# A change to a kernel

A Trainium2 kernel in Tile. Each change is traced through the code before it is run; then its result is given, and at the end why.

## The inputs

From the reference program:

~~~python
D_MODEL = 1024
BATCH = 1
SEQ = 512
DEPTH = 2
MEM_LEN = 256
D_FF = 2816
CONV_CH = 256
CONV_W = 31
SC_CH = 256
SC_W = 3
N_HEADS = 8
HEAD_DIM = 64
ATT_W = N_HEADS * HEAD_DIM
IDX_HEADS = 4
IDX_DIM = 64
TOPK_MAX = 256
Q_BLOCK = 128
ROPE_THETA = 10000.0
XA_HEADS = 4
XA_DIM = D_MODEL // XA_HEADS
MIX_W = CONV_CH + SC_CH + ATT_W
SPLIT_SIZES = (CONV_CH, CONV_CH,
               SC_CH, SC_CH, SC_CH,
               ATT_W, ATT_W, ATT_W,
               IDX_HEADS * IDX_DIM, IDX_DIM, IDX_HEADS)
N_IN = sum(SPLIT_SIZES)
SPLIT_POINTS = tuple(int(v) for v in np.cumsum(SPLIT_SIZES)[:-1])
IDX_SCALE = (IDX_HEADS ** -0.5) * (IDX_DIM ** -0.5)
EPS = 1e-6
MLA_HEADS = 4
MLA_NOPE = 128
MLA_ROPE = 64
MLA_V = 128
MLA_Q_RANK = 384
MLA_KV_RANK = 256
MLA_ROPE_BASE = 10000.0
GLA_HEADS = 4
GLA_DK = 32
GLA_DV = 64
GLA_GATE_RANK = 16
GLA_GATE_NORM = 16.0
GLA_CHUNK = 64
RET_HEADS = 4
RET_DK = 32
RET_DV = 64
RET_CHUNK = 64
RET_ROPE_BASE = 10000.0
D_IN = sum(IN_SIZES)
def setup_inputs(seed=0):
    out = dict(first_inputs(seed))
    for name, value in second_inputs(seed + 1).items():
        if name != "x":
            out[name + "_2"] = value
    return out
def setup_inputs(seed=0):
    import zlib
    import numpy as np
    out = dict(_drawn_inputs(seed))
    spreads = {}
    factors = {'ffn1_norm': 3.982,
     'conf_ln_g': 4.667,
     'conf_ln_b': 3.669,
     'xa_norm': 8.0,
     'mem_norm': 8.0,
     'ffn2_norm': 3.561,
     'final_norm': 3.674,
     'mla_q_norm_2': 6.896,
     'mla_out_norm_2': 9.217,
     'gla_b_gate_2': 8.0,
     'gla_out_norm_2': 21.883,
     'ret_out_norm_2': 33.301,
     'ffn_norm_2': 3.228,
     'ffn_conv_b_2': 4.66,
     'final_norm_2': 21.581}
    for name, (base, spread) in spreads.items():
        noise = np.random.default_rng([zlib.crc32(name.encode()), seed]).standard_normal(out[name].shape)
        drawn = base * np.exp(spread * noise) if base else spread * noise
        out[name] = __import__('jax').numpy.asarray(drawn.astype(out[name].dtype))
    for name, factor in factors.items():
        out[name] = (out[name] * factor).astype(out[name].dtype)
    return out
~~~

## The kernel

This version passes the check below. Parts that the changes do not touch are left out, as marked.

~~~python
from contextlib import ExitStack
from fractions import Fraction
import numpy as np
import concourse.bass as bass
from concourse import mybir
F32 = mybir.dt.float32
F32R = mybir.dt.float32r
I32 = mybir.dt.int32
AF = mybir.ActivationFunctionType
ALU = mybir.AluOpType
P = 128
D, F, S, M = 1024, 2816, 512, 256
# ... lines 13 to 19 left out
LAG = 8.0
# ... lines 21 to 27 left out
def _feat(w, kt=None):
# ... lines 29 to 36 left out
def prep(inp):
# ... lines 38 to 57 left out
    for l in range(DEPTH):
        w = a["w_in"][l]
        head = np.concatenate([w[:, first], np.zeros((D, P - 68), w.dtype)], 1)
        w1.append(_feat(np.concatenate([head, w[:, order]], 1)))
        wv1.append(_tok(w[:, v], 512, 2))
# ... lines 63 to 70 left out
    cq, ckv, kr, gq, gk, gv, gl, gg, rq, rk, rv, rg = [np.arange(off[i], off[i + 1]) for i in range(12)]
    order = np.concatenate([gq, gk, rq, rk, cq, ckv, gg, rg])
# ... lines 73 to 77 left out
    for l in range(DEPTH):
        w = a["w_in_2"][l]
        head = np.concatenate([w[:, first], np.zeros((D, P - 80), w.dtype)], 1)
        w2.append(_feat(np.concatenate([head, w[:, order]], 1)))
        wv2.append(_tok(w[:, np.concatenate([gv, rv])], 512, 2))
        uq.append(_feat(a["mla_w_uq_2"][l][:, np.concatenate([nope, rope])]))
        ukv.append(_feat(a["mla_w_ukv_2"][l][:, kn]))
        uv.append(_tok(a["mla_w_ukv_2"][l][:, kn + 128], 512, 2))
    o["w_in2"], o["w_v2"] = np.stack(w2), np.stack(wv2)
    o["uq"], o["ukv"], o["uv"] = np.stack(uq), np.stack(ukv), np.stack(uv)
    o["w_out2"] = np.stack([_feat(a["w_out_2"][l]) for l in range(DEPTH)])
    o["gla_w"] = np.ascontiguousarray(a["gla_w_gate_2"])
    c = []
    for l in range(DEPTH):
        for n in ("ffn1_norm", "mix_norm", "xa_norm", "mem_norm", "ffn2_norm"):
            c.append(_cols(a[n][l]))
        for t in range(2):
            c.append(a["conf_dw"][l][:, t * P:(t + 1) * P].T)
        c += [_cols(a["conf_dw_b"][l]), _cols(a["conf_ln_g"][l]), _cols(a["conf_ln_b"][l])]
        for t in range(2):
            c.append(a["sc_dw"][l][:, t * P:(t + 1) * P].T)
    c.append(_cols(a["final_norm"]))
    for l in range(DEPTH):
        for n in ("attn_norm", "mla_q_norm", "mla_kv_norm", "mla_out_norm", "gla_b_gate", "gla_out_norm",
                  "ret_out_norm", "ffn_norm"):
            c.append(_cols(a[n + "_2"][l]))
        for t in range(FT):
            c.append(a["ffn_conv_w_2"][l][:, t * P:(t + 1) * P].T)
        c.append(_cols(a["ffn_conv_b_2"][l]))
    c.append(_cols(a["final_norm_2"]))
# ... lines 108 to 111 left out
def consts():
# ... lines 113 to 127 left out
    cm, sm = np.cos(ang), np.sin(ang) * sgn[:, None]
# ... lines 129 to 136 left out
    kd = np.exp(lg[h4][None, :] * (127.0 - r)[:, None])
    cd = np.exp(lg[h4] * 128.0)[:, None]
    bd = (h4[:, None] == (np.arange(256) // 64)[None, :]).astype(f)
    sc = 32.0 ** -0.5
    o["tab"] = np.stack([cm, sm, cr, sr]).astype(f)
    o["c2"] = np.concatenate([dt * sc, qd, kd * sc, cd, bd, half], 1).astype(f)
    lv = []
    for l in range(7):
        s = 1 << l
        i = np.arange(64)
        lv.append((r[:, None] // (2 * s) == (i // s)[None, :]) & (r[:, None] % (2 * s) < s))
    o["lv"] = np.concatenate(lv, 1).astype(np.int32)
    return o
def drain(*gens):
    for g in gens:
        for _ in g:
            pass
# ... lines 154 to 159 left out
def chain(*gens):
    for g in gens:
        yield from g
class Build:
    def __init__(self, tc, ctx, A, dbg):
        self.tc, self.nc, self.A, self.dbg = tc, tc.nc, A, dbg
        nc = tc.nc
        self.cp = ctx.enter_context(tc.tile_pool(name="cp", bufs=1))
# ... lines 168 to 184 left out
        self.one = self.cp.tile([P, P], F32, name="one")
        nc.gpsimd.memset(self.one, 1.0)
# ... lines 187 to 192 left out
    def weave(self, lead, total, *sides, lag=LAG):
        self.done, spent = 0.0, [0.0] * len(sides)
        self.log, self.pin, self.lag = [], None, lag
        for c in lead:
            self.done += c
            self.aside = True
            for i, (g, need) in enumerate(sides):
                while g is not None and spent[i] < need * self.done / total:
                    n = next(g, None)
                    if n is None:
                        break
                    spent[i] += n
            self.aside = False
        self.log = []
    def mm(self, *a, **k):
        i = self.nc.tensor.matmul(*a, **k).ins
        if self.aside:
            self.log.append((self.done, i.name))
        elif self.log:
            while self.log and self.log[0][0] <= self.done - self.lag:
# ... lines 213 to 216 left out
    def constants2(self, pool):
        nc, A = self.nc, self.A
# ... lines 219 to 223 left out
        at = 0
        for n, w in (("dt", 512), ("qd", 128), ("kd", 128), ("cd", 1), ("bd", 256), ("half", 2)):
            setattr(self, n, k2[:, at:at + w])
            at += w
# ... lines 228 to 234 left out
    def wload(self, src, kt, cols=P):
        nc = self.nc
        n = kt * cols
# ... lines 238 to 255 left out
    def proj(self, out, src, xs):
        kt = len(xs)
        k = 0
        while k < kt:
            c = min(8, kt - k)
            if kt - k > 8:
                c = -(-(kt - k) // -(-(kt - k) // 8))
            hi, lo = self.wload(src[:, k:k + c], c)
            for j in range(c):
                xh, xl = xs[k + j]
                self.mm3(out, hi[:, j], lo[:, j], xh, xl, k + j == 0, k + j == kt - 1)
                yield 0.65 * out.shape[-1] / S
            k += c
    def proj_tok(self, outs, src, xs, cols):
        mm = self.mm
        g, _, ks, _ = src.shape
# ... lines 272 to 284 left out
    def split(self, t, g=None, to=None):
        nc = self.nc
        h, l = to or self.operand()
        if g is None:
            nc.scalar.activation(h, t, AF.Copy)
            self.last = nc.vector.tensor_tensor(l, t, h.bitcast(F32), op=ALU.subtract)
        else:
            nc.scalar.activation(h, t, AF.Copy, scale=g)
            self.last = nc.vector.scalar_tensor_tensor(l, t, g, h.bitcast(F32), op0=ALU.mult, op1=ALU.subtract)
        return h, l
    def squares(self, tiles, n=S, scale=None):
        nc = self.nc
        acc = self.sp.tile([P, S], F32, name="acc")[:, :n]
        for k, t in enumerate(tiles):
            c = 1.0 if scale is None else scale[:, k:k + 1]
            if k == 0:
                nc.scalar.activation(acc, t, AF.Square, scale=c)
            else:
                sq = self.sp.tile([P, S], F32, name="sq")[:, :n]
                nc.scalar.activation(sq, t, AF.Square, scale=c)
                nc.gpsimd.tensor_tensor(acc, acc, sq, op=ALU.add)
        return acc
# ... lines 307 to 309 left out
    def parts(self, r):
        h, l = [self.sp.tile([P, 32], F32R, name="part", bufs=4)[:, :r.shape[-1]] for _ in range(2)]
# ... lines 312 to 314 left out
    def means(self, accs, by=None):
        by = self.one[:, 0:1] if by is None else by
# ... lines 317 to 326 left out
    def rsqrt(self, v, out):
# ... lines 328 to 330 left out
        for _ in range(3):
# ... lines 332 to 334 left out
    def rstd(self, accs, d, eps, pool=None, name="tiny", by=None):
        pm = self.means(accs, by)
        n = pm.shape[-1]
        v, r = self.tiny(n), self.tiny(n, pool, name)
        self.nc.vector.tensor_scalar(v, pm, 1.0 / d, eps, op0=ALU.mult, op1=ALU.add)
        self.rsqrt(v, r)
        return r
# ... lines 342 to 348 left out
    def wide(self, r, pool=None, name="rstd"):
        n = r.shape[-1] * P
        o = (pool or self.sp).tile([P, n], F32, name=name)
        self.nc.scalar.activation(o, self.spread(r), AF.Copy)
        return o
# ... lines 354 to 362 left out
    def attend(self, sm, jobs, cost, depth=2):
        nc = self.nc
        def first(j):
# ... lines 366 to 368 left out
            p = sm.tile([P, S], F32, name="p", bufs=depth)[:, :w]
            mx = sm.tile([P, 1], F32, name="mx", bufs=depth + 4)
            sums = sm.tile([P, 1], F32, name="sums", bufs=depth + 4)
# ... lines 372 to 374 left out
            ph = sm.tile([P, S], F32R, name="ph", bufs=depth + 1)[:, :w]
            return self.split(p, sums, to=(ph, sm.tile([P, S], F32R, name="pl", bufs=depth + 1)[:, :w]))
        def turned(i, j, p):
# ... lines 378 to 382 left out
            pT = sm.tile([P, S], F32, name="pT", bufs=2)[:, :w]
# ... lines 384 to 388 left out
        def values(j, pT):
            nkb = j["w"] // P
            for m, o in enumerate(j["outs"]()):
                for kb in range(nkb):
                    self.mm(o, j["v"](kb, m), pT[:, kb * P:(kb + 1) * P], start=kb == 0, stop=kb == nkb - 1)
            late = j["done"]()
            if late is not None:
                more.append(late)
        one, two, more = [], [], []
        def step():
            more[:] = [g for g in more if next(g, None) is not None]
            if len(two) > 0:
                values(*two.pop(0))
            if len(one) > depth or (one and i is None):
                k, j, p = one.pop(0)
                two.append((j, turned(k, j, p)))
        for i, j in enumerate(jobs):
            one.append((i, j, first(j)))
# ... lines 407 to 409 left out
        while one or two or more:
# ... lines 411 to 416 left out
    def ffn(self, xs, rs, gu, dn, conv=None, half=True, mid=None):
        nc = self.nc
        with ExitStack() as c:
# ... lines 420 to 422 left out
            for m in range(FT):
                pg, pu = self.ps(), self.ps()
                drain(self.proj(pg, gu[m, 0], xs))
                if m == 0:
                    rs = rs()
                drain(self.proj(pu, gu[m, 1], xs))
# ... lines 429 to 442 left out
                nc.scalar.activation(t1, t1, AF.Silu)
# ... lines 444 to 447 left out
                hs.append(self.split(t2, to=(h, l)))
                if mid is not None and m == 3:
                    with self.tc.issue_after(self.last.ins):
                        mid()
            for m in range(KT):
                py = self.ps()
                drain(self.proj(py, dn[m], hs))
# ... lines 455 to 458 left out
    def norm(self, g, eps=1e-6, tok=None):
        xs = [self.split(self.x[k], g[:, k:k + 1]) for k in range(KT)]
        if tok is None:
            return xs, lambda: self.wide(self.rstd([self.squares(self.x)], D, eps))
        r = self.rstd([self.squares(self.x)], D, eps, tok, "rtok")
        return xs, self.wide(r), r
    def finish(self, g, out, eps=1e-6):
        nc = self.nc
        x = self.x
        acc = self.squares(x[:-1])
# ... lines 469 to 471 left out
        for i in range(ST):
            for t in (acc, sq):
                self.mm(pm[:, i:i + 1], t[:, i * P:(i + 1) * P], self.one[:, 0:1], start=t is acc, stop=t is sq)
# ... lines 475 to 478 left out
        with self.tc.tile_pool(name="fin", bufs=1) as fp:
# ... lines 480 to 490 left out
    def two_norms(self, gf, ga, pool, eps=1e-6):
# ... lines 492 to 495 left out
        xs = [self.split(x[k], gg[:, k:k + 1]) for k in range(KT)]
        a1, a2 = [self.sp.tile([P, S], F32, name="acc") for _ in range(2)]
# ... lines 498 to 510 left out
        def late():
            r = self.wide(r1)
# ... lines 513 to 515 left out
        return xs, self.wide(rtok), rtok, late()
    def proj_group(self, src, xs, fn, g):
        kt = len(xs)
        for n in range(0, src.shape[0], g):
            hi, lo = self.wload(src[n:n + g], g * kt)
            for i in range(g):
                out = self.ps()
                for j, (xh, xl) in enumerate(xs):
                    self.mm3(out, hi[:, i * kt + j], lo[:, i * kt + j], xh, xl, j == 0, j == kt - 1)
                    yield 0.65
                fn(n + i, out)
    def add_proj(self, src, ys, k0):
        def add(m, py):
            self.nc.vector.tensor_tensor(self.x[m], py, self.x[m], op=ALU.add)
        return self.proj_group(src[:, :, k0:k0 + len(ys)], ys, add, 2)
    def trig(self):
        nc, A = self.nc, self.A
        pi = self.sp.tile([P, S], I32, name="sq")
        nc.gpsimd.dma_start(pi, A["pos"].to_broadcast([P, S]))
        r, k = [self.sp.tile([P, S], F32, name="acc") for _ in range(2)]
# ... lines 536 to 543 left out
        for i in range(6):
            u = Fraction(2) ** (-5 - 8 * i)
            q = (rest // u) * u
            parts.append(float(q))
# ... lines 548 to 575 left out
    def mem_stats(self, rp):
        nc, A = self.nc, self.A
# ... lines 578 to 587 left out
        self.mrt = self.rstd([acc], D, 1e-6, self.cp, "mrt")
        self.mrs = self.wide(self.mrt, self.cp, "mrs")
    def mixer1(self, l, g, conf, sc, gmem, rp, kvp):
        nc, A = self.nc, self.A
        dw, dwb, lng, lnb = conf
        with ExitStack() as c:
            mp = c.enter_context(self.tc.tile_pool(name="mix", bufs=1))
# ... lines 595 to 598 left out
            s4 = lambda: mp.tile([P, S], F32, name="s4", bufs=5)
            xs, rs, rtok = self.norm(g, tok=mp)
            W = A["w_in1"][l]
            cosr = mp.tile([P, S], F32, name="cosr")
            sinr = mp.tile([P, S], F32, name="sinr")
# ... lines 604 to 607 left out
            drain(self.proj(p0, W[0], xs))
            nc.vector.tensor_tensor(wr[64:96], p0[64:96], rs[64:96], op=ALU.mult)
            self.rope(tmp, p0, cosr, sinr, [ki[0:64], ki[64:128]], rows=64)
            wtok = mp.tile([P, 16], F32, name="wtok")
# ... lines 612 to 617 left out
            for t in range(2):
                pq = self.ps()
                drain(self.proj(pq, W[1 + t], xs))
                o = s4()
                self.rope(tmp, pq, cosr, sinr, [o])
                qi.append(o)
            sco = [None]
            for b in range(1, 4):
                w = (b + 1) * P
                sb = mp.tile([P, w], F32, name=f"sco{b}")
# ... lines 628 to 642 left out
                sco.append(sb)
            def topk(*blocks):
                for b in blocks:
                    m8 = mp.tile([P, 8], F32, name=f"m8{b}")
                    for _ in range(TOPK // 8):
# ... lines 648 to 652 left out
            for t in range(2):
                pv, pg = self.ps(), self.ps()
                drain(self.proj(pv, W[3 + t], xs))
                drain(self.proj(pg, W[5 + t], xs))
                sg = tmp()
                h = mp.tile([P, S + 30], F32, name=f"ha{t}")
# ... lines 659 to 663 left out
                ha.append(h)
            ya, yb, kk, qq = [], [], [], []
            vt = [mp.tile([P, S], F32, name=f"v{t}") for t in range(4)]
            def conv():
                acc = []
                for t in range(2):
                    ya.append(s4())
                    acc.append(s4())
# ... lines 672 to 693 left out
            def heads():
                for lst, o0, nm in ((kk, 7, "k"), (qq, 11, "q")):
                    for t in range(4):
                        pp = self.ps()
                        yield from self.proj(pp, W[o0 + t], xs)
                        o = mp.tile([P, S], F32, name=f"{nm}{t}")
                        self.rope(tmp, pp, cosr, sinr, [o])
                        lst.append(o)
                pv = [self.ps() for _ in range(4)]
                yield from self.proj_tok(pv, A["w_v1"][l, 0], xs, 512)
                for t in range(4):
                    nc.scalar.activation(vt[t], pv[t], AF.Copy, scale=rtok[:, t:t + 1])
            def short():
                for t in range(2):
                    pc, ph = self.ps(), self.ps()
                    yield from self.proj(pc, W[15 + t], xs)
                    yield from self.proj(ph, W[17 + t], xs)
# ... lines 711 to 720 left out
                    yield from self.proj(pb, W[19 + t], xs)
                    bt = mp.tile([P, S], F32, name=f"bt{t}")
                    nc.vector.tensor_tensor(bt, pb, rs, op=ALU.mult)
                    nc.vector.tensor_tensor(bt, bt, cv, op=ALU.mult)
                    yb.append(bt)
            cv = conv()
            top, top3 = topk(1, 2), topk(3)
            self.weave(chain(heads(), short()), 93, (top, 24), (cv, 63), (top3, 2))
            drain(top, cv)
            c1.close()
            sm = c.enter_context(self.tc.tile_pool(name="mixs", bufs=2))
            yc = [self.operand() for _ in range(4)]
            jobs = []
            po = {}
            def job(qb, h):
# ... lines 736 to 744 left out
                def done():
                    if h % 2:
                        o = po[qb, hp]
                        self.split(o, to=(yc[hp][0][:, cs], yc[hp][1][:, cs]))
                return dict(w=w, scores=scores, scale=0.125, mask=sco[qb] if qb else self.caus[:, 384:],
                            v=lambda kb, m: vt[kb][:, h * 64:(h + 1) * 64], outs=outs, done=done)
            kT = kvp.tile([P, KT, M], F32, name="kT")
            vm = kvp.tile([P, MT, D], F32, name="vm")
            att = lambda qbs: self.attend(sm, [job(qb, h) for qb in qbs for h in range(8)], lambda j: j["w"] / P)
            def swish():
                pm = self.ps(S, "b")
                for t in range(2):
                    self.mm(pm, self.one, ya[t], start=t == 0, stop=t == 1)
                for t in range(2):
                    nc.vector.scalar_tensor_tensor(ya[t], pm, -1.0 / 256, ya[t], op0=ALU.mult, op1=ALU.add)
                sq = self.squares(ya)
                yield 3.0
                r = self.parts(self.rstd([sq], 256, 1e-5))
                yield 3.0
                r = self.spread(r)
                for t in range(2):
                    nc.vector.tensor_tensor(ya[t], ya[t], r, op=ALU.mult)
                    nc.scalar.activation(ya[t], ya[t], AF.Silu, bias=lnb[:, t:t + 1], scale=lng[:, t:t + 1])
                yab.extend(self.split(y) for y in ya + yb)
                yield 3.0
            yab = []
            att1, ln = att((0, 1, 2)), swish()
            self.weave(self.mem_kv(l, gmem, rp, mp, kT, vm), 42, (att1, 44), (ln, 20), (top3, 20))
            drain(ln, top3)
            att2 = chain(att1, att((3,)))
            self.weave(self.add_proj(A["w_out1"][l], yab, 0), 21, (att2, 36))
            drain(att2)
            for _ in self.add_proj(A["w_out1"][l], yc, 4):
                pass
        return kT, vm
    def mem_kv(self, l, g, rp, mp, kT, vm):
        nc, A = self.nc, self.A
        ms = []
        for k in range(KT):
            t = rp.tile([P, M], F32, name="mraw", bufs=1)
            nc.sync.dma_start(t, A["memT"][k * P:(k + 1) * P])
            h = mp.tile([P, M], F32R, name="mh", bufs=KT)
            lo = mp.tile([P, M], F32R, name="ml", bufs=KT)
            ms.append(self.split(t, g[:, k:k + 1], to=(h, lo)))
        for n in range(KT):
            pk = self.ps(M)
            yield from self.proj(pk, A["xa_k"][l, n], ms)
            nc.vector.tensor_tensor(kT[:, n], pk, self.mrs, op=ALU.mult)
        for n in range(2):
            pv = [self.ps() for _ in range(MT)]
            yield from self.proj_tok(pv, A["xa_v"][l, n], ms, 512)
            for t in range(MT):
                nc.scalar.activation(vm[:, t, n * 512:(n + 1) * 512], pv[t], AF.Copy, scale=self.mrt[:, t:t + 1])
    def cross(self, l, g, kT, vm):
        nc, A = self.nc, self.A
        with ExitStack() as c:
            qp = c.enter_context(self.tc.tile_pool(name="xq", bufs=1))
            tp = c.enter_context(self.tc.tile_pool(name="xt", bufs=6))
            sm = c.enter_context(self.tc.tile_pool(name="xs", bufs=2))
# ... lines 804 to 807 left out
            def queries(n0, n1):
                for n in range(n0, n1):
                    pq = self.ps()
                    yield from self.proj(pq, A["xa_q"][l, n], xs)
                    t = qp.tile([P, S], F32, name=f"xq{n}")
                    nc.vector.tensor_tensor(t, pq, rs, op=ALU.mult)
                    q.append(t)
            ys = [None] * 8
            yp = c.enter_context(self.tc.tile_pool(name="xy", bufs=1))
            def job(h, qb):
                cs = slice(qb * P, (qb + 1) * P)
                if qb == 0:
                    for m in range(2):
                        ys[2 * h + m] = (yp.tile([P, S], F32R, name=f"yh{2 * h + m}"),
                                         yp.tile([P, S], F32R, name=f"yl{2 * h + m}"))
                po = []
                def scores(ps):
                    for j in range(2):
                        self.mm(ps, q[2 * h + j][:, cs], kT[:, 2 * h + j], start=j == 0, stop=j == 1)
                def outs():
                    t = self.ps(256) if qb % 2 else self.po.tile([P, 512], F32, name="po")
                    po.extend([t[:, :P], t[:, P:2 * P]])
                    return po
                def done():
                    for m in range(2):
                        y = ys[2 * h + m]
                        self.split(po[m], to=(y[0][:, cs], y[1][:, cs]))
                return dict(w=M, scores=scores, scale=0.0625, mask=self.caus[:, :M],
                            v=lambda kb, m: vm[:, kb, h * 256 + m * P:h * 256 + (m + 1) * P], outs=outs, done=done)
            drain(queries(0, 2))
            att = self.attend(sm, [job(h, qb) for h in range(4) for qb in range(4)], lambda j: 1.0)
            self.weave(queries(2, 8), 31.2, (att, 11))
            self.weave(self.add_proj(A["xa_o"][l], ys[:4], 0), 21, (att, 4))
            drain(att)
            drain(self.add_proj(A["xa_o"][l], ys[4:], 4))
    def linear(self, sm, mp, at, qe, kd, vt, v0, dec, res, nm):
# ... lines 844 to 853 stand in the diff
                self.mm(pu[:, 256 * (c - c0):256 * (c - c0 + 1)], kt[:, c], vt[c][:, v0:v0 + 256],
                        start=True, stop=True)
            nc.vector.tensor_tensor(u[:, c0:c0 + n], pu.rearrange("p (c v) -> p c v", v=256),
                                    self.bd[:, None].to_broadcast([P, n, 256]), op=ALU.mult)
# ... lines 858 to 864 stand in the diff
            po = self.ps(2 * P, "b").rearrange("p (i t) -> p i t", t=P)
            for i in range(2):
                if c:
                    self.mm(po[:, i], u[:, c - 1, i * P:(i + 1) * P], qe[:, cs], start=True, stop=False,
                            skip_group_check=True)
                for s in range(2):
                    h = 2 * i + s
                    self.mm(po[64 * s:64 * s + 64, i], vt[c][:, v0 + 64 * h:v0 + 64 * h + 64], a[:, h],
                            start=c == 0, stop=True, skip_group_check=True)
# ... lines 874 to 880 stand in the diff
            for i in range(2):
                t = self.sp.tile([P, S], F32, name="acc" if i else "sq")
                nc.scalar.activation(t, o[:, i], AF.Square)
                sq.append(t)
            yield 1.0
        rs = self.parts(self.rstd(sq, 64, 1e-6, by=self.half))
        yield 4.0
        for k, (o, g, gate, out, at) in enumerate(ins):
            for i in range(2):
                rp = self.ps(S, "b")
                rb = [self.sp.tile([P, S], F32, name="sq").bitcast(F32R) for _ in range(2)]
                for t, u in zip(rb, rs):
                    c0 = 16 * k + 8 * i
                    nc.vector.tensor_copy(t.rearrange("p (c e) -> p c e", e=64),
                                          u[:, c0:c0 + 8][:, :, None].to_broadcast([P, 8, 64]))
                yield 1.5
# ... lines 897 to 905 stand in the diff
        gqn, gkvn, gmo, gb, ggo, gro = par
        ys = [None] * 8
        ch = lambda t: t.rearrange("p (c t) -> p c t", t=P)
        with ExitStack() as cx:
            op = cx.enter_context(self.tc.tile_pool(name="m2", bufs=1))
            W = A["w_in2"][l]
            lat = lambda: op.tile([P, S], F32, name="lat", bufs=10)
            kr = op.tile([P, S], F32, name="kr")
# ... lines 914 to 919 stand in the diff
                yield from self.proj(p, W[n], xs)
                fn(p, out)
                return out
            with ExitStack() as ci:
                mp = ci.enter_context(self.tc.tile_pool(name="m2i", bufs=1))
                tp = ci.enter_context(self.tc.tile_pool(name="m2t", bufs=6))
                sm = ci.enter_context(self.tc.tile_pool(name="m2s", bufs=2))
                tmp = lambda: tp.tile([P, S + 2], F32, name="t")[:, :S]
                new = lambda nm, *w: mp.tile([P, *(w or (S,))], F32, name=nm)
                def tables(i, by):
                    cos, sin = tmp(), tmp()
                    nc.sync.dma_start(cos, A["tab"][i])
                    nc.sync.dma_start(sin, A["tab"][i + 1])
# ... lines 933 to 940 stand in the diff
                drain(self.proj(p0, W[0], xs))
                nc.vector.tensor_tensor(gl[64:96], p0[64:96], rs[64:96], op=ALU.mult)
                self.rope(tmp, p0, cos, sin, [kr[0:64], kr[64:128]], rows=64)
                gq = get(one(1, early[:, 0], lambda p, o: nc.vector.scalar_tensor_tensor(
                    o, p, 32.0 ** -0.5, rs, op0=ALU.mult, op1=ALU.mult)))
                wg = new("wg", P)
                nc.sync.dma_start(wg[64:80], A["gla_w"][l])
                pz = self.ps(S, "b")
                self.mm(pz, wg[64:80], gl[64:80], start=True, stop=True)
                z, e = tmp(), tmp()
                nc.vector.tensor_scalar(z, pz, gb, None, op0=ALU.add)
                nc.vector.scalar_tensor_tensor(e, z, -1.0, z, op0=ALU.mult, op1=ALU.min)
                nc.scalar.activation(e, e, AF.Exp)
                nc.scalar.activation(e, e, AF.Ln, bias=self.one[:, 0:1])
                nc.vector.scalar_tensor_tensor(z, z, 0.0, e, op0=ALU.min, op1=ALU.subtract)
                b = new("b")
                for c in range(4):
# ... lines 958 to 968 stand in the diff
                    for t in range(2):
                        ckv.append((yield from one(8 + t, lat(), mul)))
                def heads():
# ... lines 972 to 996 stand in the diff
                            trig.extend(tables(0, rq1))
                        o = lat()
                        if t < 4:
                            nc.vector.tensor_tensor(o, p, rq1, op=ALU.mult)
                            qn.append(o)
                        else:
                            self.rope(tmp, p, *trig, [o])
                            qr.append(o)
                    def key(t, p):
                        o = lat()
                        nc.vector.tensor_tensor(o, p, rkv, op=ALU.mult)
                        kn.append(o)
                    yield from self.proj_group(A["uq"][l], qs, query, 2)
                    rkv = self.wide(rkt)
                    yield from self.proj_group(A["ukv"][l], kvs, key, 4)
                    pv = [self.ps() for _ in range(4)]
                    yield from self.proj_tok(pv, A["uv"][l, 0], kvs, 512)
                    for t in range(4):
                        nc.scalar.activation(mv[t], pv[t], AF.Copy, scale=rkt[:, t:t + 1])
                def retention():
                    nc.gpsimd.tensor_tensor(ch(rqd), ch(rq), self.qd[:, None].to_broadcast([P, 4, P]), op=ALU.mult)
                    def at(c):
                        cs = slice(c * P, (c + 1) * P)
                        a = tmp()
                        for h in range(4):
                            hs = slice(32 * h, 32 * h + 32)
                            pt = self.ps(P, "b")
                            self.mm(pt, rk[hs, cs], rq[hs, cs], start=True, stop=True)
                            nc.vector.tensor_tensor(a[:, h * P:(h + 1) * P], pt, self.dt[:, h * P:(h + 1) * P],
                                                    op=ALU.mult)
                            yield 0.4
                        return ch(a)
                    def kd(t):
                        pt = self.ps(3 * P, "b").rearrange("p (c t) -> p c t", t=P)
# ... lines 1031 to 1037 stand in the diff
                def gated():
                    qk = tmp()
                    nc.gpsimd.tensor_tensor(qk, gq, gk, op=ALU.mult)
                    def ready(lv):
                        s = 1 << lv
                        nb = S // (2 * s)
                        two = lambda t: t.rearrange("p (n t) -> p n t", t=2 * s)
                        d = tmp()
                        lo_, hi_ = two(b)[:, :, :s], two(b)[:, :, s:]
                        cm = two(b)[:, :, s - 1:s].to_broadcast([P, nb, s])
                        nc.vector.tensor_tensor(two(d)[:, :, :s], cm, lo_, op=ALU.subtract)
                        nc.vector.tensor_tensor(two(d)[:, :, s:], hi_, cm, op=ALU.subtract)
                        nc.scalar.activation(d, d, AF.Exp, scale=0.0625)
                        lk, lq = tmp(), lq4[lv % 2]
                        for h in range(4):
                            hs = slice(32 * h, 32 * h + 32)
                            r4 = lambda t: t[hs].rearrange("p (c n t) -> p c n t", c=4, t=2 * s)[:, :, :, s:]
                            nc.gpsimd.tensor_tensor(lq[hs, :, h].rearrange("p c (n t) -> p c n t", t=s), r4(gq),
                                                    r4(d), op=ALU.mult)
                        nc.vector.tensor_tensor(lk, gk, d, op=ALU.mult)
                        return lk
                    lks = [ready(0)]
                    yield 8.0
                    pd = self.ps(16, "b")
                    for c in range(4):
                        self.mm(pd[:, 4 * c:4 * c + 4], qk[:, c * P:(c + 1) * P], self.bd[:, 0:256:64],
                                start=True, stop=True)
                    ad = sm.tile([P, 16], F32, name="ad")
# ... lines 1066 to 1071 left out
                    for lv in range(7):
                        s = 1 << lv
                        if lv < 6:
                            lks.append(ready(lv + 1))
                        mk = self.lv[:, None, 64 * lv:64 * lv + 64].to_broadcast([P, 4, 64])
                        for c in range(4):
                            cs = slice(c * P, (c + 1) * P)
                            pt = self.ps(256, "b")
                            self.mm(pt, lks[lv][:, cs], lq4[lv % 2][:, c].rearrange("p h t -> p (h t)"),
                                    start=True, stop=True)
                            nc.vector.copy_predicated(
                                al[:, :, c].rearrange("p h (n t) -> p h n t", t=2 * s)[:, :, :, s:],
                                mk.rearrange("p h (n t) -> p h n t", t=s),
                                pt.rearrange("p (h n t) -> p h n t", h=4, t=s))
                            yield 1.0
                    ex, dl = tmp(), tmp()
                    nc.scalar.activation(ex, b, AF.Exp, scale=0.0625)
                    nc.vector.tensor_copy(ends, ch(ex)[:, :, P - 1])
                    nc.gpsimd.tensor_tensor(gqd, gq, ex, op=ALU.mult)
                    nc.vector.tensor_tensor(ch(dl), ch(b)[:, :, P - 1:].to_broadcast([P, 4, P]), ch(b),
                                            op=ALU.subtract)
                    nc.scalar.activation(dl, dl, AF.Exp, scale=0.0625)
                    nc.gpsimd.tensor_tensor(kdl, gk, dl, op=ALU.mult)
                def gated_out():
                    def at(c):
                        return al[:, :, c]
                        yield
                    def kd(t):
                        pt = self.ps(3 * P, "b").rearrange("p (c t) -> p c t", t=P)
# ... lines 1101 to 1118 stand in the diff
                sq = self.squares([o])
                yield 1
                r = self.parts(self.rstd([sq], 128, 1e-6))
                yield 1
                r = self.spread(r)
                nc.vector.tensor_tensor(o, o, r, op=ALU.mult)
                ys[h] = self.split(o, gmo[:, h:h + 1])
            def job(h, qb):
                r0 = 64 * (h % 2)
                w = (qb + 1) * P
                cs = slice(qb * P, w)
                po = []
                def scores(ps):
                    self.mm(ps, qn[h][:, cs], kn[h][:, :w], start=True, stop=False, skip_group_check=True)
                    self.mm(ps, qr[h // 2][r0:r0 + 64, cs], kr[r0:r0 + 64, :w], start=False, stop=True,
                                     skip_group_check=True)
                def outs():
                    po.append(self.ps(P))
                    return po
                def done():
                    if qb == 0:
                        os[h] = sm.tile([P, S], F32, name="o")
                    o = os[h]
                    nc.scalar.activation(o[:, cs], po[0], AF.Copy)
                    if qb == 3:
                        return norm(h, o)
# ... lines 1145 to 1151 stand in the diff
    nc = tc.nc
    with ExitStack() as ctx:
        B = Build(tc, ctx, A, dbg)
        x = B.x
        c1 = ExitStack()
        rp = c1.enter_context(tc.tile_pool(name="rope", bufs=1))
        B.cos = rp.tile([P, S], F32, name="cos")
        B.sin = rp.tile([P, S], F32, name="sin")
        def tables():
            B.constants()
            B.trig()
            B.mem_stats(rp)
        for l in range(DEPTH):
            g1, gm, gx, gmem, g2 = [B.take(8) for _ in range(5)]
            dw, dwb, lng, lnb, sc = B.take(62), B.take(2), B.take(2), B.take(2), B.take(6)
            xs, rs = B.norm(g1)
            B.ffn(xs, rs, A["ffn1_gu"][l], A["ffn1_d"][l], mid=tables if l == 0 else None)
            B.probe(f"a{l}", x)
            with tc.tile_pool(name="kv", bufs=1) as kvp:
                kT, vm = B.mixer1(l, gm, (dw, dwb, lng, lnb), sc, gmem, rp, kvp)
                B.probe(f"b{l}", x)
                B.cross(l, gx, kT, vm)
                B.probe(f"c{l}", x)
            xs, rs = B.norm(g2)
            if l == DEPTH - 1:
                c1.close()
                B.constants2(ctx.enter_context(tc.tile_pool(name="c2", bufs=1)))
# ... lines 1179 to 1181 left out
        for l in range(DEPTH):
            ga, gqn, gkvn, gmo, gb, ggo, gro, gn = [B.take(n) for n in (8, 3, 2, 4, 1, 2, 2, 8)]
            cw, cb = B.take(66), B.take(22)
            late = iter(())
            if l == 0:
                xs, rs, rtok, late = B.two_norms(gf, ga, B.c2)
            else:
                xs, rs, rtok = B.norm(ga, tok=B.c2)
            B.mixer2(l, xs, rs, rtok, (gqn, gkvn, gmo, gb, ggo, gro), late)
# ... lines 1191 to 1196 left out
def kernel(**inputs):
    import concourse.bacc as _bacc
    import concourse.tile as _tile
    from concourse.bass_utils import run_bass_kernel_spmd as _run
    arrays = {f"in_{n}_dram": np.ascontiguousarray(v) for n, v in prep(inputs).items()}
    nc = _bacc.Bacc("TRN2", target_bir_lowering=False, num_devices=1)
    A = {n[3:-5]: nc.dram_tensor(n, v.shape, mybir.dt.from_np(v.dtype), kind="ExternalInput").ap()
         for n, v in arrays.items()}
# ... lines 1205 to 1209 left out
~~~

## The check

Each version is built for the chip and then run in the instruction-level simulator with its race detector on. The run must end, and the outputs must be finite and agree with the reference within bounds. A version can fail by a data race, a semaphore race, a deadlock, NaN or inf, wrong values, a read of memory that it has not written, or a refusal by the build. The simulator fills memory that was never written with NaN and refuses most reads of bytes that still belong to an earlier tile. Tile gives a tile its slot at its first write; tiles of one tag take their slots in the order in which the code first writes them, while other ready work may be reordered; a deadlock over slots is found when the kernel is built.

## Change 1, to the kernel above

~~~diff
--- before.py
+++ after.py
@@ -844,10 +844,11 @@
         nc = self.nc
         o = mp.tile([P, 2, S], F32, name="lo" + nm)
         res.append(o)
-        kt = sm.tile([P, 3, P], F32, name="kt" + nm, bufs=1)
+        a = yield from at(0)
+        kt = sm.tile([P, 3, P], F32, name="kt", bufs=1)
         kd(kt)
         yield 3.0
-        u = sm.tile([P, 3, 256], F32, name="u" + nm, bufs=1)
+        u = sm.tile([P, 3, 256], F32, name="u", bufs=1)
         for c0, n in ((0, 2), (2, 1)):
             pu = self.ps(256 * n, "b")
             for c in range(c0, c0 + n):
@@ -858,7 +859,6 @@
             yield 1.5
         for c in (1, 2):
             nc.vector.scalar_tensor_tensor(u[:, c], u[:, c - 1], dec(c), u[:, c], op0=ALU.mult, op1=ALU.add)
-        a = yield from at(0)
         for c in range(4):
             cs = slice(c * P, (c + 1) * P)
             ahead = (yield from at(c + 1)) if c < 3 else None
@@ -874,7 +874,7 @@
             nc.scalar.activation(o[:, :, cs], po, AF.Copy)
             a = ahead
             yield 1.5
-    def heads_out(self, ins):
+    def heads_out(self, ins, room):
         nc = self.nc
         sq = []
         for o, _, _, _, _ in ins:
@@ -897,9 +897,9 @@
                 for c in range(ST):
                     self.turn(rp[:, c * P:(c + 1) * P], *[t[:, c * P:(c + 1) * P] for t in rb])
                 nc.vector.tensor_tensor(o[:, i], o[:, i], rp, op=ALU.mult)
-                nc.vector.scalar_tensor_tensor(o[:, i], o[:, i], g[:, i:i + 1], gate[:, i], op0=ALU.mult,
+                nc.vector.scalar_tensor_tensor(o[:, i], o[:, i], g[:, i:i + 1], gate()[:, i], op0=ALU.mult,
                                                op1=ALU.mult)
-                out[at + i] = self.split(o[:, i])
+                out[at + i] = self.split(o[:, i], to=room())
                 yield 0.5
     def mixer2(self, l, xs, rs, rtok, par, late=()):
         nc, A = self.nc, self.A
@@ -914,6 +914,7 @@
             m4 = op.tile([P, 4, S], F32, name="m4")
             mv = [m4[:, t] for t in range(4)]
             qn, qr, kn = [], [], []
+            gate, ro, go = {}, [], []
             mul = lambda p, o: nc.vector.tensor_tensor(o, p, rs, op=ALU.mult)
             def one(n, out, fn):
                 p = self.ps()
@@ -933,8 +934,13 @@
                     nc.vector.tensor_tensor(cos, cos, by, op=ALU.mult)
                     nc.vector.tensor_tensor(sin, sin, by, op=ALU.mult)
                     return cos, sin
-                early = new("early", 6, S)
-                nc.gpsimd.memset(early[:, 2:], 0.0)
+                early = new("early", 2, S)
+                pair = lambda: mp.tile([P, 2, S], F32, name="pair", bufs=5)
+                lq4 = []
+                for _ in range(2):
+                    t = pair()
+                    nc.gpsimd.memset(t, 0.0)
+                    lq4.append(t.rearrange("p a (c h t) -> p (a c) h t", c=2, h=4))
                 cos, sin = tables(0, rs)
                 gl = tmp()
                 p0 = self.ps()
@@ -958,11 +964,10 @@
                     cs = slice(c * P, (c + 1) * P)
                     nc.vector.tensor_tensor_scan(b[:, cs], self.one, z[:, cs], 0.0, op0=ALU.mult, op1=ALU.add)
                 gk = get(one(2, early[:, 1], mul))
-                lq4 = [early[:, i:i + 2].rearrange("p a (c h t) -> p (a c) h t", c=2, h=4) for i in (2, 4)]
                 tr = new("tri", 3, S)
                 rq, rk, rqd = tr[:, 0], tr[:, 1], tr[:, 2]
                 vt = [new(f"v{t}") for t in range(4)]
-                cq, ckv, gate, low_rank = [], [], {}, []
+                cq, ckv = [], []
                 def low():
                     for t in range(3):
                         cq.append((yield from one(5 + t, lat(), mul)))
@@ -972,25 +977,18 @@
                     cosr, sinr = tables(2, rs)
                     for n, o in ((3, rq), (4, rk)):
                         yield from one(n, o, lambda p, o: self.rope(tmp, p, cosr, sinr, [o]))
+                def values():
                     pv = [self.ps() for _ in range(4)]
                     yield from self.proj_tok(pv, A["w_v2"][l, 0], xs, 512)
                     for t in range(4):
                         nc.scalar.activation(vt[t], pv[t], AF.Copy, scale=rtok[:, t:t + 1])
-                def gates():
-                    for i in (1, 0):
-                        gt = new(f"gate{i}", 2, S)
-                        for t in range(2):
-                            yield from one(10 + 2 * i + t, gt[:, t], mul)
-                            if i and t:
-                                rkt = self.rstd([akv], 256, 1e-6, sm, "rkt")
-                                rq1 = self.wide(self.rstd([aq], 384, 1e-6))
-                                low_rank.extend((rkt, rq1))
-                        nc.scalar.activation(gt, gt, AF.Silu)
-                        gate[i] = gt
                 def up():
-                    rkt, rq1 = low_rank
-                    qs = [self.split(cq[t], gqn[:, t:t + 1]) for t in range(3)]
-                    kvs = [self.split(ckv[t], gkvn[:, t:t + 1]) for t in range(2)]
+                    aq, akv = self.squares(cq), self.squares(ckv)
+                    rkt = self.rstd([akv], 256, 1e-6, sm, "rkt")
+                    rq1 = self.wide(self.rstd([aq], 384, 1e-6))
+                    halves = lambda t: (t[:, 0].bitcast(F32R), t[:, 1].bitcast(F32R))
+                    qs = [self.split(cq[t], gqn[:, t:t + 1], to=halves(pair())) for t in range(3)]
+                    kvs = [self.split(ckv[t], gkvn[:, t:t + 1], to=halves(pair())) for t in range(2)]
                     trig = []
                     def query(t, p):
                         if t == 3:
@@ -1031,7 +1029,7 @@
                         for c in range(3):
                             self.mm(pt[:, c], rk[:, c * P:(c + 1) * P], self.ident, start=True, stop=True)
                         nc.vector.tensor_tensor(t, pt, self.kd[:, None].to_broadcast([P, 3, P]), op=ALU.mult)
-                    yield from self.linear(sm, mp, at, rqd, kd, vt, 256, lambda c: self.cd, ro, "r")
+                    yield from self.linear(sm, op, at, rqd, kd, vt, 256, lambda c: self.cd, ro, "r")
                 al = new("al", 4, 4, P)
                 gs = new("gs", 2, S)
                 gqd, kdl, ends = gs[:, 0], gs[:, 1], new("ends", 4)
@@ -1101,18 +1099,14 @@
                         for c in range(3):
                             self.mm(pt[:, c], kdl[:, c * P:(c + 1) * P], self.ident, start=True, stop=True)
                         nc.scalar.activation(t, pt, AF.Copy)
-                    yield from self.linear(sm, mp, at, gqd, kd, vt, 0, lambda c: ends[:, c:c + 1], go, "g")
-                ro, go = [], []
+                    yield from self.linear(sm, op, at, gqd, kd, vt, 0, lambda c: ends[:, c:c + 1], go, "g")
                 levels, ret, gla = gated(), retention(), gated_out()
-                self.weave(heads(), 31, (levels, 23))
-                self.weave(low(), 26, (levels, 17), (ret, 16), (late, 9))
+                self.weave(heads(), 10.5, (levels, 9))
+                self.weave(low(), 26, (levels, 17), (late, 9))
+                self.weave(values(), 20.5, (levels, 14), (ret, 4.5))
                 drain(levels, late)
-                aq, akv = self.squares(cq), self.squares(ckv)
-                self.weave(gates(), 21, (ret, 2), (gla, 12))
+                self.weave(up(), 23, (chain(ret, gla), 22))
                 drain(ret, gla)
-                side = self.heads_out([(ro[0], gro, gate[1], ys, 6), (go[0], ggo, gate[0], ys, 4)])
-                self.weave(up(), 23, (side, 14))
-                drain(side)
             sm = cx.enter_context(self.tc.tile_pool(name="m2a", bufs=2))
             os = {}
             def norm(h, o):
@@ -1145,7 +1139,18 @@
                 return dict(w=w, scores=scores, scale=192.0 ** -0.5, mask=self.caus[:, 384 - P * qb:],
                             v=lambda kb, m: mv[kb][:, h * P:(h + 1) * P], outs=outs, done=done)
             att = self.attend(sm, [job(h, qb) for h in range(4) for qb in range(4)], lambda j: j["w"] / P, 3)
-            self.weave(self.add_proj(A["w_out2"][l], ys[4:], 4), 21, (att, 64), lag=0.0)
+            def gates():
+                for i in (1, 0):
+                    gt = sm.tile([P, 2, S], F32, name=f"gate{i}", bufs=1)
+                    for t in range(2):
+                        yield from one(10 + 2 * i + t, gt[:, t], mul)
+                    nc.scalar.activation(gt, gt, AF.Silu)
+                    gate[i] = gt
+            side = self.heads_out([(ro[0], gro, lambda: gate[1], ys, 6), (go[0], ggo, lambda: gate[0], ys, 4)],
+                                  lambda: [sm.tile([P, S], F32R, name=n, bufs=4) for n in ("yh", "yl")])
+            self.weave(gates(), 21, (att, 30), (side, 10))
+            drain(side)
+            self.weave(self.add_proj(A["w_out2"][l], ys[4:], 4), 21, (att, 34), lag=0.0)
             drain(att)
             drain(self.add_proj(A["w_out2"][l], ys[0:4], 0))
 def body(tc, A, out, dbg=None):
~~~

### Trace

1. Hunks, in order.
   - `linear`: `a = yield from at(0)` moves ahead of `kt`; tags `"kt"+nm` and `"u"+nm` become shared `"kt"` and `"u"`, bufs=1.
   - `heads_out`: gains `room`; `gate` becomes a callable; the splits write into `room()`.
   - `mixer2` names: `gate, ro, go` are hoisted.
   - `early` shrinks from 6 to 2 rows; new tag `pair` (5 x [P,2,S]); `lq4` now lives in two pairs.
   - `heads` is cut into `heads` and `values`; `gates` moves to the attention phase; the statistics move into `up`, whose splits now have their operands in `pair`.
   - `lo*` tiles move from `mp` to `op`. The weaves are re-budgeted. `gate{i}`, `yh`, `yl` go into pool m2a.

2. Shared `kt`/`u`, one slot each. Can `gla` want `kt` while `ret` still needs it? The driver is `chain(ret, gla)`, so every `ret` instruction precedes `gla`'s first. The last readers of `u` and `kt` are matmuls and a DVE op of `ret`, none of which depends on `gla`. The slot therefore frees, and Tile orders the reuse. For `gla`, `at(0)` returns `al[:, :, 0]` without a yield, and `al` is complete after `drain(levels, late)`.

3. Does `ret` read `vt` before `values` writes it? In that weave `ret` has budget 4.5 over 20.5. Its costs are 4 x 0.4 = 1.6, then `yield 3.0`, giving 4.6. The next trip issues the matmul on `vt[c]`. It needs 4.6 < 4.5*done/20.5, so done > 20.95. The body of `proj_tok` is left out, but the earlier total 31 for two projections (2 x 8 x 0.65 = 10.4) plus this one agrees with 4 x 8 x 0.65 = 20.8. That gives a need of 4.57, so `ret` stops at 4.6 and resumes under `up`, after the `vt` activations. The margin is thin but on the right side.
   `rq` and `rk` come from `heads`, finished earlier.

4. `tmp` has 6 slots, and `ret` now holds `a` across other users.
   - `heads` weave: levels take their first step (8.0) at once, holding `qk` and `lk0`, with `cosr`, `sinr`: 4 across the first rope. The second step comes at done > 9.33, where `qk` is consumed by `pd`: then `cosr`, `sinr`, `lk0`, only 3 across the second rope. `d` is released by readers that need nothing later.
   - In the old budget (23 over 31) the ropes ran with `cosr`, `sinr`, `qk`, `lk0`: also 4. So rope's left-out temporaries fit beside 4 held tiles.
   - `values`: `a`, two `lk`, one `d`: 4.
   - `up`: `cos`, `sin`, `a`, `ahead`: 4 across the ropes at t = 4, 5.
   The peak equals the one already proven to fit.

5. `pair`: two slots go to `lq4`, then five allocations in `up` (3 `qs` + 2 `kvs`). Three are free and two must come from `lq4`, whose last readers are the level matmuls, all before `up` by `drain(levels, late)`. Are the bytes initialised? `memset(t, 0.0)` covers each whole pair before `ready` writes its diagonal blocks; `p a (c h t) -> p (a c) h t` gives [P,4,4,64], the old view. `halves` bitcasts each row to F32R, and `split` writes both rows before `mm3` reads them. The ACT and DVE writes are through the F32R view, so the dtype form matches the ordinary operands.

6. `rs` now stays alive until `gates`. The `rstd` tag sees `rs`, in layer 0 the `r` of `late`, then `rq1` and `rkv`. `rkv` is made after the last query has read `rq1`, so at most two are needed at once; the old `gates` also held `rs` and `rq1` together.

7. `lat`, 10 slots: `cq`, `ckv` (5) are last read by the squares and splits at the start of `up`; `qn`, `qr`, `kn` need 4+2+4 = 10 afterwards. Those reads wait on nothing later.

8. `xs` operands now live through `gates`, while attention's `norm` calls `self.split(o, gmo...)` into the operand pool, whose size is left out. Suppose it holds only `xs`. Then `ys[0]` waits for the last gate projection. Can that close a cycle?
   - Attention is issued during `gates` up to 30*20.8/21 = 29.7 units, i.e. jobs 0 to 11 (head sums 10, 10, 10).
   - With depth 3 the values of job 8, first of head 2, come with job 12, outside this weave. So no write of `os[2]`, which would need `os[0]`'s slot (tag `o`, 2 slots), sits before the end of `gates`.
   - No matmul in the weave reads `ys[0]`, so the lag edges on lead matmuls do not pass through it.
   The gate projections finish, `xs` frees, the split proceeds: delay only.

9. Is `gate[1]` or `gate[0]` asked for too early? Side budget is 10 over 21. `heads_out` costs 1+1+4 = 6, then 1.5, 0.5, 1.5, 0.5. The first `gate()` is evaluated when resuming at spent 7.5, done > 15.75; `gate[1]` is set as the lead passes 10.4. After the first tensor, spent is 10.0 and the final need is 9.905, so the second tensor's `gate[0]` runs only in `drain(side)`, when `gates` is exhausted. The closures find both keys.

10. Scratch in `sp` and parts. `heads_out` holds two `acc` and two `sq` until its `rstd`, at done about 4.2, attention near 6 units; head 0's `norm` begins near job 7, later. Parts: two held by `heads_out` plus two by one `norm` = 4 slots. The pair of `sq` held over `yield 1.5` meets `norm`'s `spread`; in the old weave `wide(rkt)` fell at done 11.7 with side spent 7.5, the same held state, so that coexistence fits.

11. PSUM. `ret` and `gla` finish each bank's reading before yielding. `rp` of `heads_out` gets its slot only at its first `turn`, after the yield, and is consumed before the next yield. `gates` holds one `p` across yields, as `add_proj` does. The Trainium skill's PSUM page says two engines on one bank and quadrant must be ordered; these pairs share tiles, so Tile inserts waits.

12. Space. Input phase: pair +20 KiB, early -8, gates -8, shared `kt`/`u` -4.5 (1.5+3), `lo*` only moved: about -0.5 KiB. Attention phase: p 6, ph/pl 16, pT 4, o 4, gates 8, yh/yl 16, about 54 KiB, under the closed m2i/m2t/m2s (about 53 + 12 and more). `ro`, `go` sit in `op`, so they survive that close. `yh`/`yl` have 4 slots for 4 splits and live to the projection of `ys[4:]`.

13. Weighing. No step ends in a certain fault. The riskiest new access is `ys[0]`'s operand against the held `xs`; it closes because `weave(gates(), 21, (att, 30), (side, 10))` stops before head 2 writes `os[2]`. The next is `vt`, closed by 4.6 > 4.57. The remaining doubt lies in left-out pool sizes and rope. The forecast is a pass.

Verdict before the run: it passes the check (chance of passing: 80 in 100).

### Result

The version read memory that it had not written, or went out of bounds.

~~~text
RuntimeError: Attempt to read data for sbuf tensor log_18976 (id: 2993) accessed memory that's potentially conflicting with
  - hh_15939 (line 446, 
~~~

## Trying a fix

The message, cut after `line 446,`, says that a read of `log_18976`, the `"lo" + nm` tile of `gated_out`, met bytes of `hh_15939`; line 446 lies in `ffn`. So `log` was read unwritten. `up` yields likely 11.7 + 5.2 + 2.6 = 19.5, and the side may reach 22 * 19.5 / 23 = 18.65. `ret` has 18.4 - 4.6 = 13.8 left; `gla` then takes 3.0, 1.5 and 1.5, passing the limit at 19.8 before its first copy into `o`. Only the call `self.weave(up(), 23, (chain(ret, gla), 22))` holds the chain. On return Python closes it, and `yield from` closes the suspended `gla` with it. `drain(ret, gla)` then finds nothing, while `heads_out` squares `go[0]`. A repair can keep the chain alive until drained; a name there does so without moving work. The other printed sides of `weave` are named or held.

~~~diff
--- before.py
+++ after.py
@@ -1106,6 +1106,7 @@
                 self.weave(values(), 20.5, (levels, 14), (ret, 4.5))
                 drain(levels, late)
-                self.weave(up(), 23, (chain(ret, gla), 22))
-                drain(ret, gla)
+                scans = chain(ret, gla)
+                self.weave(up(), 23, (scans, 22))
+                drain(scans)
             sm = cx.enter_context(self.tc.tile_pool(name="m2a", bufs=2))
             os = {}
~~~

The name `scans` outlives the call, so `drain(scans)` resumes `gla` where it stopped and all four column blocks of `log` are written before `heads_out` reads them. No tile or byte is added, but the four loop trips of `gla` are now issued, which could show a slot or space fault. The faulty version was already built with the attention phase and ran through `ret`, which speaks against a deadlock or an early read of `vt`. The outputs remain untested. Chance of passing: 88 in 100.

The patched version passed the check.

The run confirms the cure: with the chain named, the rest of `gla` is emitted and the check passes; the patched version was not run on a chip. It gives up nothing of the change and adds no order.

"at 19.8 before its first copy into `o`" is false. The guessed 2.6 for `proj_tok` should be 5.2 by step 3's count, so the limit is 21.14 and `gla` stops after that copy, at 21.3. The patch adds three trips.

## Why change 1 failed

The deciding rule is Python's generator lifetime, applied to the code: an unfinished generator that nothing holds is closed, and `yield from` passes the close inward. Before the change `ret` and `gla` went to `weave` directly and their names outlived the call, so `drain(ret, gla)` could resume both. By the code, a chip would run the same incomplete program on stale bytes, so it would be harmed (not run).

The trace in hindsight. Step 2 stopped short. "The driver is `chain(ret, gla)`, so every `ret` instruction precedes `gla`'s first" is true of the order, and its slot argument holds, but it did not ask whether all of `gla` is emitted. No step tested `drain(ret, gla)` after that weave.

Adding the printed yields, as step 3 did for `ret`, gives 13.8 + 12 = 25.8 left against a budget of 22, so the drain had real work to do. `mixer1` prints the safe form: `att2 = chain(att1, att((3,)))`, then `drain(att2)`.

Step 13 is the false step: it puts the remaining doubt in left-out pool sizes and rope, and forecasts a pass, while this drain had not been tested. The recounts in steps 3, 8, 9 and 12 hold up.

To carry over. When a change wraps generators in a temporary `chain` and later drains the inner ones, compare the remaining yields with the weave's budget. If the chain can stop early, dropping it closes the inner generator and the drain emits nothing for it.
